# A change to a kernel

A Trainium2 kernel in Tile. Each change is traced through the code before it is run; then its result is given, and at the end why.

## The inputs

From the reference program:

~~~python
D_MODEL = 2048
BATCH = 1
SEQ = 512
DEPTH = 1
N_META = 16
ATTN_WIDTH = D_MODEL // 2
CONV_WIDTH = D_MODEL - ATTN_WIDTH
HEAD_DIM = 128
N_ATTN_HEADS = ATTN_WIDTH // HEAD_DIM
CONV_K = 3
D_FF = -(-(8 * D_MODEL) // (3 * 256)) * 256
Q_BLOCK = 128
IN_COLS = 3 * ATTN_WIDTH + 3 * CONV_WIDTH
EPS = 1e-6
kernel_name = "hymba_stickbreak_shortconv_swiglu"
_drawn_inputs = setup_inputs
def setup_inputs(seed: int = 0) -> dict:
    key = jax.random.key(seed)
    ks = jax.random.split(key, 16)
    f32 = jnp.float32
    def gain(k, shape):
        return 1.0 + 0.02 * jax.random.normal(k, shape, f32)
    return {
        "x": jax.random.normal(ks[0], (BATCH, SEQ, D_MODEL), f32),
        "meta_tokens": jax.random.normal(ks[1], (N_META, D_MODEL), f32),
        "g_mix": gain(ks[2], (DEPTH, D_MODEL)),
        "w_in": jax.random.normal(ks[3], (DEPTH, D_MODEL, IN_COLS), f32) * D_MODEL ** -0.5,
        "g_q": gain(ks[4], (DEPTH, HEAD_DIM)),
        "g_k": gain(ks[5], (DEPTH, HEAD_DIM)),
        "conv_w": jax.random.normal(ks[6], (DEPTH, CONV_K, CONV_WIDTH), f32) * CONV_K ** -0.5,
        "g_attn_out": gain(ks[7], (DEPTH, ATTN_WIDTH)),
        "g_conv_out": gain(ks[8], (DEPTH, CONV_WIDTH)),
        "w_out": jax.random.normal(ks[9], (DEPTH, D_MODEL, D_MODEL), f32) * D_MODEL ** -0.5,
        "g_ffn": gain(ks[10], (DEPTH, D_MODEL)),
        "w_gate": jax.random.normal(ks[11], (DEPTH, D_MODEL, D_FF), f32) * D_MODEL ** -0.5,
        "w_up": jax.random.normal(ks[12], (DEPTH, D_MODEL, D_FF), f32) * D_MODEL ** -0.5,
        "w_down": jax.random.normal(ks[13], (DEPTH, D_FF, D_MODEL), f32) * D_FF ** -0.5,
    }
def setup_inputs(seed=0):
    import zlib
    import numpy as np
    out = dict(_drawn_inputs(seed))
    spreads = {}
    factors = {'g_q': 8.0, 'g_k': 8.0, 'g_attn_out': 5.297, 'g_conv_out': 5.618, 'g_ffn': 5.113}
    for name, (base, spread) in spreads.items():
        noise = np.random.default_rng([zlib.crc32(name.encode()), seed]).standard_normal(out[name].shape)
        drawn = base * np.exp(spread * noise) if base else spread * noise
        out[name] = __import__('jax').numpy.asarray(drawn.astype(out[name].dtype))
    for name, factor in factors.items():
        out[name] = (out[name] * factor).astype(out[name].dtype)
    return out
~~~

## The kernel

This version passes the check below. Parts that the changes do not touch are left out, as marked.

~~~python
import math
from contextlib import ExitStack, nullcontext
import concourse.bass as bass
import concourse.tile as tile
from concourse import mybir
from concourse.masks import make_identity
from concourse._compat import with_exitstack
F32 = mybir.dt.float32
F32R = mybir.dt.float32r
AF = mybir.ActivationFunctionType
ALU = mybir.AluOpType
PSUM = bass.MemoryType.PSUM
P = 128
D = 2048
SEQ = 512
META = 16
L = META + SEQ
HEADS = 8
FF = 5632
KT = D // P
FT = FF // P
CHUNKS = (4, 6, 6, 6)
T2 = SEQ // 2
EPS = 1e-6
Q0 = [0, 112, 240, 368, 496]
@with_exitstack
def hybrid_layer(ctx: ExitStack, tc: tile.TileContext, xT, w_in, w_out, w_gu, w_down, vecs, out):
    nc = tc.nc
    ve, sc, gp, pe = nc.vector, nc.scalar, nc.gpsimd, nc.tensor
    def open_pool(name, bufs=1, **kw):
        return tc.alloc_tile_pool(name=name, bufs=bufs, reuse_waits="tile", **kw)
    keep = ctx.enter_context(tc.tile_pool(name="keep", bufs=1))
# ... lines 33 to 41 left out
    def t512(cols=SEQ, tag="t", bufs=6):
        n_tmp[0] += 1
        return tmp.tile([P, cols], F32, tag=tag, bufs=bufs, name=f"tmp{n_tmp[0]}")
    def small(name):
        return sm.tile([P, 512], F32, tag="sm", name=name)
    vec = keep.tile([P, 75], F32, name="vec")
# ... lines 48 to 53 left out
    ones = const.tile([P, P], F32, name="ones")
    ve.memset(ones, 1.0)
    one = const.tile([P, 1], F32, name="one")
# ... lines 57 to 60 left out
    ident = const.tile([P, P], F32, name="ident")
    make_identity(nc, ident)
    later = const.tile([P, P], F32, name="later")
# ... lines 64 to 67 left out
    carry = const.tile([P, P], F32R, name="carry")
    ve.tensor_copy(carry, later)
    ve.tensor_copy(carry[0:1, :], ones[0:1, :])
    ones_r = keep.tile([P, P], F32R, name="ones_r")
    ve.tensor_copy(ones_r, ones)
    later_r = const.tile([P, P], F32R, name="later_r")
    ve.tensor_copy(later_r, later)
    gq_s = const.tile([P, 1], F32, name="gq_s")
    ve.tensor_scalar(gq_s, g_q, 1.0 / math.sqrt(P), None, ALU.mult)
    acc_h = hpool.tile([P, SEQ], F32, name="acc_h")
    hpool.tile([P, 24], F32, name="pad_h")
    sw_in = sw.tile([P, 6 * 8 * P], F32, name="sw_in")
    sw_split = sw.tile([P, 6 * 8 * P], F32R, name="sw_split")
    def w_place(t, n, i):
        return t[:, i * n * P : (i + 1) * n * P]
    FIRST = ((0, 2), (2, 4), (4, 8), (8, 12), (12, 16))
    CB = 2
    OUT_TILES = [k + 8 * half for k in range(8) for half in (1, 0)]
# ... lines 86 to 95 left out
    CONV = len(pairs)
    def gate_up(f):
        return 8, [w_gu[n, f, k] for k in range(2) for n in range(2)]
    def two_down(j, n):
        return 2 * n, [
            w_down[4 * j + m : 4 * j + m + 3 : 2, k, :, : n * P].rearrange("t p c -> p t c") for k in range(2) for m in range(2)
        ]
# ... lines 103 to 111 left out
    QUADS = ("11", "12", "22", "21")
    SIX = CONV + FT + KT // 4
# ... lines 114 to 120 left out
    S_AHEAD = 2
    READ_FIRST = range(CONV + FT, SIX)
    latest, opened, put_off = [None], [None], []
    def load_first(i):
        _, a, b = pieces[i]
        at = w_place(sw_in, 8, 2 + (i + 1) % 2 * 2 + a // 8)
        raws.append(at[:, a % 8 * P : (a % 8 + b - a) * P])
        src = w_in[i % 2 * -8 + 8, a // 8][:, a % 8 * P : (a % 8 + b - a) * P]
        tc.keep_in_program_order(nc.sync.dma_start(raws[i], src))
    def quad_place(i, q):
        m = QUADS.index(q)
        return w_place(sw_in, pairs[i][0], m if i < SIX else (4 * (i - SIX) + m) % 6)
    def load_quad(i, q):
        if i < len(pairs):
            n, srcs = pairs[i]
            quads[i, q] = quad_place(i, q)
            src, dst = srcs[("11", "12", "21", "22").index(q)], quads[i, q]
            if len(src.shape) == 3:
                dst = dst.rearrange("p (t c) -> p t c", t=2)
            nc.sync.dma_start(dst, src)
    def load_wide(g, i):
        if i < len(groups_w[g]):
            wide[g, i] = w_place(sw_in, 8, i % 4)
            return nc.sync.dma_start(wide[g, i], groups_w[g][i])
        load_quad((0, CONV)[g], QUADS[i % 4])
    def load_next(i, q):
        m = QUADS.index(q)
        if i == CONV - 1:
            load_wide(1, m)
        elif i < SIX:
            load_quad(i + 1, q)
            if i + 1 == SIX and m == 3:
                load_quad(SIX + 1, QUADS[0])
        else:
            load_quad(i + 1 + (m + 2) // 4, QUADS[(m + 2) % 4])
    def split_quad(src, n, half=None, later=False):
        if half is None:
            at = (len(split_w) + 1) % (S_AHEAD + 1) * 16 * P
# ... lines 159 to 163 left out
        def low():
            latest[0] = ve.tensor_tensor(lo, src, hi.bitcast(F32), ALU.subtract)
# ... lines 166 to 169 left out
    def add_quads(i, name, a, b):
        n = pairs[i][0]
        sums[name] = w_place(sw_in, n, (4 if n == 8 else 6) + ((name == "t3") ^ i % 2))
        return ve.tensor_tensor(sums[name], a, b, ALU.add)
    def add_t3(i, b):
        t3 = add_quads(i, "t3", b["12"], b["22"])
        if i == CONV + 1:
            tc.keep_in_program_order(t3)
        load_next(i, "12")
    def add_last(i, b):
        ve.tensor_tensor(sums["t2"], sums["t2"], b["21"], ALU.add)
        load_next(i, "21")
    FIRST_ORDER = (5, 0, 1, 2, 3, 4, 6)
    def prepare():
        kind, i, s = pieces[len(split_w)]
        with tc.high_priority():
# ... lines 186 to 203 left out
                    def rest():
                        low()
                        if i - 1 == CONV:
                            add_quads(i, "t1", b["11"], b["12"])
                        load_next(i, "11")
# ... lines 209 to 232 left out
            elif s == 5:
                split_quad(b["21"], n)
                if not swapped:
                    add_last(i, b)
            else:
                if swapped:
                    with tc.issue_after(latest[0].ins):
                        add_last(i, b)
                split_quad(sums["t2"], n)
                if i + 1 == SIX:
                    load_quad(SIX + 1, QUADS[1])
    def next_w():
        ahead = max(min(n_first, used[0] + 6), used[0] + 1 + S_AHEAD)
        if used[0] < n_first:
            ahead = min(ahead, n_first + 1)
        while len(split_w) < min(len(pieces), ahead):
            if n_first < len(split_w) <= n_first + S_AHEAD:
                with tc.issue_after(read_q0[3].ins):
                    prepare()
            else:
                prepare()
        used[0] += 1
        return split_w[used[0] - 1]
    waiting = []
    def after(k_tiles, work):
        waiting.append([k_tiles, work])
    def tick():
        for w in waiting:
            w[0] -= 1
        while any(w[0] <= 0 for w in waiting):
            w = next(w for w in waiting if w[0] <= 0)
            waiting.remove(w)
            w[1]()
    def product_steps(parts, acts, n):
        k, last = 0, n - 1
        while k <= last:
            hi, lo = next_w()
            ws = [(hi[:, a : a + P], lo[:, a : a + P]) for a in range(0, hi.shape[-1], P)]
            for n_part, (ps, a, b) in enumerate(parts):
                for i, (wh, wl) in enumerate(ws):
                    ah, al = acts[k + i]
                    pe.matmul(ps, wh, ah[:, a:b], start=k + i == 0, stop=False)
                    for w, x in ((wl, ah), (wh, al)) if used[0] <= n_first else ((wh, al), (wl, ah)):
                        pe.matmul(ps, w, x[:, a:b], start=False, stop=k + i == last and x is (al if used[0] <= n_first else ah))
                    if (n_part * len(ws) + i + 1) % len(parts) == 0:
                        tick()
            k += len(ws)
            yield
    def product(parts, acts):
        for _ in product_steps(parts, acts, len(acts)):
            pass
    def split(hi, lo, src, eng=ve):
        return sc.copy(hi, src), eng.tensor_tensor(lo, src, hi.bitcast(F32), ALU.subtract)
    def rsqrt(dst, v, n, y=None, t=None, eng=ve, times=None):
        y = t512(n, "r", 3) if y is None else y
        t = t512(n, "r", 3) if t is None else t
        sc.activation(y[:, :n], v, AF.Ln)
        sc.activation(y[:, :n], y[:, :n], AF.Exp, scale=-0.5)
        last = sc.activation(t[:, :n], y[:, :n], AF.Square)
        if times is not None:
            eng.tensor_tensor(y[:, :n], y[:, :n], times, ALU.mult)
        eng.scalar_tensor_tensor(t[:, :n], t[:, :n], -0.5, v, ALU.mult, ALU.mult)
        eng.scalar_tensor_tensor(dst, t[:, :n], 1.5, y[:, :n], ALU.add, ALU.mult)
        return last
    def square_sum(acc, src, first, s=None, eng=gp):
        if first:
            sc.activation(acc, src, AF.Square)
        else:
            s = t512(src.shape[-1], "r", 3)[:, : src.shape[-1]] if s is None else s
            sc.activation(s, src, AF.Square)
            eng.tensor_tensor(acc, acc, s, ALU.add)
    dram = ctx.enter_context(tc.tile_pool(name="dram", bufs=1, space=bass.MemoryType.DRAM))
    accp = open_pool("accp")
    xpool = open_pool("xpool", KT, side="right")
    H = L // 2
    n_tiles = [npool.tile([P, 2, L + 48], F32R, name=f"n{k}")[:, :, 40:] for k in range(KT)]
    n_parts = [[t[:, part] for part in range(2)] for t in n_tiles]
    npool.tile([P, 52], F32, name="pad_n")
    n_hl = []
    accs = [rpool.tile([P, L], F32, name=f"acc_x{i}") for i in range(2)]
    acc = accs[0]
    ms, r, eps_r2, r2 = accs[1], rpool.tile([P, L], F32, name="r"), accs[1], acc
    def x_scale():
        ve.tensor_tensor(acc, acc, accs[1], ALU.add)
        for a in (0, H):
            ps = small(f"ssx{a}")
            pe.matmul(ps[:, :H], ones, acc[:, a : a + H], start=True, stop=True)
            ve.tensor_scalar(ms[:, a : a + H], ps[:, :H], 1.0 / D, EPS, ALU.mult, ALU.add)
        rsqrt(r, ms, L)
        gp.tensor_scalar(eps_r2, ms, EPS, 0.0, ALU.mult, ALU.add)
        gp.tensor_tensor(r2, r, r, ALU.mult)
    xts = []
    def load_x(k):
        xts.append(xpool.tile([P, L], F32, tag="xt", name=f"xt{k}"))
        nc.sync.dma_start(xts[k], xT[k])
    def split_x(k):
        nh, nl = (t[:, :L] for t in n_parts[k])
        g = g_mix[:, k : k + 1]
        sc.activation(nh, xts[k], AF.Copy, scale=g)
        ve.scalar_tensor_tensor(nl, xts[k], g, nh.bitcast(F32), ALU.mult, ALU.subtract)
        n_hl.append((nh, nl))
    def square_x(k):
        if k < 2:
            sc.activation(accs[k], xts[k], AF.Square)
        else:
            s = t512(L, "r", 3)
            sc.activation(s, xts[k], AF.Square)
            ve.tensor_tensor(accs[k % 2], accs[k % 2], s, ALU.add)
    def flat(ps):
        return ps.rearrange("p a b -> p (a b)")[:, T2 : T2 + L]
    def parts_of_all(ps):
        return [(ps[:, 0, T2:], 0, T2), (ps[:, 1, : L - T2], T2, L)]
    def two(t):
        return t.rearrange("p (a b) -> p a b", a=2)
    def read_qk(ps, g, cols):
        raw = t512(L, "e", 2)[:, :cols]
        s = t512(L, "e2", 2)[:, :cols]
        sc.activation(s, ps, AF.Square)
        last = sc.activation(raw, ps, AF.Copy, scale=g)
        return raw, s, cols, last
    pk0 = pp.tile([P, 2, 512], F32, tag="pp", name="pk0")
    pq0 = pp.tile([P, 2, 512], F32, tag="pp", name="pq0")
# ... lines 355 to 358 left out
    for a, b in FIRST:
# ... lines 360 to 363 left out
        for k in range(max(a, 1), b):
            load_x(k)
    with tc.high_priority(1 << 20):
        for i in range(2):
            tc.keep_in_program_order(load_wide(0, i))
    for a, b in FIRST:
        for k in range(a, b):
# ... lines 371 to 374 left out
    for k in range(6):
        square_x(k)
    with tc.issue_after(read_k0[3].ins):
        for k in range(6, KT):
            square_x(k)
    after(16, x_scale)
    xpool.release()
    apool = open_pool("apool", side="right")
    kns = [apool.tile([P, 640], F32, name=f"kn{i}") for i in range(1)]
    for t in kns:
        gp.memset(t[:, L:640], 0.0)
    for tag, n in (("kh", 384), ("kl", 384), ("sh", L), ("sl", L), ("qn", SEQ), ("qh", SEQ), ("ql", SEQ), ("bh", 288), ("bl", 288), ("sp", 1344)):
        apool.tile([P, n], F32 if tag in ("qn", "sp") else F32R, tag=tag, name=f"first_{tag}")
    accp.tile([P, 48], F32, name="pad_acc")
    acc_c = accp.tile([P, SEQ], F32, name="acc_c")
    acc_a = accp.tile([P, SEQ], F32, name="acc_a")
    stpool = open_pool("stpool")
    N = T2 + 2
    C0 = META - 2
    mix_dram = dram.tile([P, 4, 8, 2 * N], F32R, name="mix_dram")
    MIX_AT = (1, 2, 0, 3)
    xpool2 = open_pool("xpool2")
    oa_dram = [dram.tile([P, 2, SEQ], F32R, name=f"oa_dram{h}") for h in range(HEADS)]
    def stage(name):
        return stpool.tile([P, 4 * N], F32R, tag="st_o", bufs=2, name=name)
    xs = {}
    def load_mix(k):
        xs[k] = xpool2.tile([P, 4, N], F32, tag="x", name=f"x_mix{k}")
        for m in range(4):
            at = C0 + m % 2 * T2
            tc.keep_in_program_order(nc.sync.dma_start(xs[k][:, m], xT[k + m // 2 * 8][:, at : at + N]))
    def mix_x(k):
        x = xs[k]
        for i in range(2):
            sc.activation(x[:, 2 * i : 2 * i + 2], x[:, 2 * i : 2 * i + 2], AF.Copy, scale=g_mix[:, k + 8 * i : k + 8 * i + 1])
        a0, a1, b0, b1 = (x[:, m] for m in range(4))
        ve.tensor_tensor(b1, b1, a1, ALU.subtract)
        ve.tensor_tensor(a1, a0, a1, ALU.subtract)
        ve.scalar_tensor_tensor(a0, b1, -1.0, a0, ALU.mult, ALU.subtract)
        ve.scalar_tensor_tensor(b0, a0, -1.0, b0, ALU.mult, ALU.subtract)
        for m in (2, 0):
            st = stage(f"st_x{k}_{m}").rearrange("p (a b n) -> p a b n", a=2, b=2)
            split(st[:, :, 0], st[:, :, 1], x[:, m : m + 2])
            gp.dma_start(mix_dram[:, 2 - m : 4 - m, k], st.rearrange("p a b n -> p a (b n)"))
    def qk_norm(read, dst, parts_of, name):
        raw, s, cols = read[:3]
        sh = apool.tile([P, L], F32R, tag="sh", name=f"sh_{name}")[:, :cols]
        sl = apool.tile([P, L], F32R, tag="sl", name=f"sl_{name}")[:, :cols]
        cuts = [(0, cols)] if cols == SEQ else [(0, T2), (T2, L)]
        split(sh, sl, s)
        def finish():
            v = t512(L, "v", 2)[:, :cols]
            for a, b in cuts:
                q = small(f"ss_{name}{a}")[:, : b - a]
                pe.matmul(q, ones_r, sh[:, a:b], start=True, stop=False)
                pe.matmul(q, ones_r, sl[:, a:b], start=False, stop=True)
                ve.scalar_tensor_tensor(
                    v[:, a:b], q, 1.0 / P, eps_r2[:, L - cols + a : L - cols + b], ALU.mult, ALU.add
                )
            rsqrt(dst, v, cols, times=raw)
            hi, lo, n = parts_of
            split(hi, lo, dst[:, :n])
        return finish
    SEG = [(0, 512), (512, 912), (912, 1344)]
    def head(h):
        if h:
            pk = pp.tile([P, 2, 512], F32, tag="pp", name=f"pk{h}")
            product(parts_of_all(pk), n_hl)
        read = read_qk(flat(pk), g_k, L) if h else read_k0
        kn = kns[0]
        kh = apool.tile([P, 384], F32R, tag="kh", name=f"kh{h}")
        kl = apool.tile([P, 384], F32R, tag="kl", name=f"kl{h}")
        after(8 if h else 19, qk_norm(read, kn[:, :L], (kh, kl, 384), f"k{h}"))
        if h:
            load_mix(h - 1)
            pq = pp.tile([P, 2, 512], F32, tag="pp", name=f"pq{h}")
            product([(pq[:, 0, :], META, L)], n_hl)
        read = read_qk(pq[:, 0, :], gq_s, SEQ) if h else read_q0
        qn = apool.tile([P, SEQ], F32, tag="qn", name=f"qn{h}")
        qh = apool.tile([P, SEQ], F32R, tag="qh", name=f"qh{h}")
        ql = apool.tile([P, SEQ], F32R, tag="ql", name=f"ql{h}")
        after(9 if h else 22, qk_norm(read, qn, (qh, ql, SEQ), f"q{h}"))
        pv = pp.tile([P, 2, 512], F32, tag="pp", name=f"pv{h}")
        product(parts_of_all(pv), n_hl)
        vt = t512(L, "e", 2)
        with tc.high_priority(0 if h else 1 << 20):
            ve.tensor_tensor(vt[:, :L], flat(pv), r, ALU.mult)
        after(6 if h else 15, lambda: attend(h, kn, kh, kl, qn, qh, ql, vt))
    def attend(h, kn, kh, kl, qn, qh, ql, vt):
        ta, tb = small(f"va{h}"), small(f"vb{h}")
        for b in range(4):
            pe.transpose(ta[:, b * P : (b + 1) * P], vt[:, b * P : (b + 1) * P], ident)
        pe.transpose(tb[:16, :P], vt[:, 512:L], ident)
        vh = apool.tile([P, 384], F32R, tag="vh", name=f"vh{h}")
        vl = apool.tile([P, 384], F32R, tag="vl", name=f"vl{h}")
        v32 = apool.tile([P, 256], F32, tag="v32", name=f"v32{h}")
        split(vh, vl, ta[:, :384])
        ve.tensor_copy(v32[:, :P], ta[:, 384:512])
        ve.tensor_copy(v32[:16, P:], tb[:16, :P])
        zs = {}
        for b in (2, 1, 0):
            zs[b] = z = small(f"z{h}_{b}")
            kk, q0 = slice(b * P, (b + 1) * P), Q0[b]
            n = SEQ - q0
            pe.matmul(z[:, :n], kh[:, kk], qh[:, q0:], start=True, stop=False)
            pe.matmul(z[:, :n], kh[:, kk], ql[:, q0:], start=False, stop=False)
            pe.matmul(z[:, :n], kl[:, kk], qh[:, q0:], start=False, stop=True)
            if b == 2:
                pe.matmul(z[:, 272:416], kn[:, 384:512], qn[:, 368:], start=True, stop=True)
                pe.matmul(z[:, 416:432], kn[:, 512:640], qn[:, 496:], start=True, stop=True)
        lw = apool.tile([P, 1344], F32, tag="lw", name=f"lw{h}")
        sp = apool.tile([P, 1344], F32, tag="sp", name=f"sp{h}")
        lb = apool.tile([P, 1344], F32, tag="lb", name=f"lb{h}")
        def causal(t, s):
            regions = {0: [(0, 112, 16)], 1: [(0, P, 0)], 2: [(0, P, 0), (272, 400, 0), (416, 432, 0)]}
            for a, b, base in regions[s]:
                v = t[:, SEG[s][0] + a : SEG[s][0] + b]
                gp.affine_select(
                    out=v, in_=v, pattern=[[1, b - a]], compare_op=ALU.is_gt, fill=0.0,
                    base=base, channel_multiplier=-1,
                )
        hl, ws = [None] * 3, [None] * 3
        for s in (2, 1, 0):
            a, b = SEG[s]
            z = zs[s][:, : b - a]
            sc.activation(lw[:, a:b], z, AF.Abs)
            sc.activation(lw[:, a:b], lw[:, a:b], AF.Exp, scale=-1.0)
            sc.activation(lw[:, a:b], lw[:, a:b], AF.Ln, bias=one[:, 0:1])
            ve.scalar_tensor_tensor(sp[:, a:b], z, 0.0, lw[:, a:b], ALU.max, ALU.add)
            ve.scalar_tensor_tensor(lb[:, a:b], z, 0.0, lw[:, a:b], ALU.min, ALU.subtract)
            causal(sp, s)
            th = apool.tile([P, b - a], F32R, tag=f"th{s}", name=f"sph{h}_{s}")
            tl = apool.tile([P, b - a], F32R, tag=f"tl{s}", name=f"spl{h}_{s}")
            split(th, tl, sp[:, a:b])
            hl[s] = (th, tl)
            if s == 2:
                late = lw[:, a : a + 288]
                ve.tensor_copy(late[:, :P], sp[:, 1184:1312])
                ve.tensor_tensor(late[:, P:144], sp[:, 1312:1328], sp[:, 1328:1344], ALU.add)
                gp.memset(late[:, 144:272], 0.0)
                ve.tensor_copy(late[:, 272:], sp[:, 1328:1344])
                bh = apool.tile([P, 288], F32R, tag="bh", name=f"bh{h}")
                bl = apool.tile([P, 288], F32R, tag="bl", name=f"bl{h}")
                split(bh, bl, late)
            else:
                gp.memset(lw[0:1, a : a + Q0[s + 1] - Q0[s]], 0.0)
        def sums(s):
            a, b = SEG[s]
            th, tl = hl[s]
            c = small(f"c{h}_{s}")
            if s == 2:
                pe.matmul(c[:, :432], later_r, th, start=True, stop=False)
                pe.matmul(c[:, :432], later_r, tl, start=False, stop=False)
                pe.matmul(c[:, P:416], ones_r, bh, start=False, stop=False)
                pe.matmul(c[:, P:416], ones_r, bl, start=False, stop=True)
            else:
                pe.matmul(c[:, : b - a], carry, th, start=True, stop=False)
                pe.matmul(c[:, : b - a], carry, tl, start=False, stop=True)
            if s:
                n, (a0, b0) = SEQ - Q0[s], SEG[s - 1]
                th, tl = hl[s - 1]
                ve.tensor_tensor(lw[0:1, b0 - n : b0], c[0:1, :n], sp[0:1, a : a + n], ALU.add)
                split(th[0:1, :], tl[0:1, :], lw[0:1, a0:b0])
                after(6, lambda: sums(s - 1))
            ve.tensor_tensor(lb[:, a:b], lb[:, a:b], c[:, : b - a], ALU.subtract)
            sc.activation(lw[:, a:b], lb[:, a:b], AF.Exp)
            causal(lw, s)
            n = (512, 400, 272)[s]
            th = apool.tile([P, b - a], F32R, tag=f"th{s}", name=f"wh{h}_{s}")
            tl = apool.tile([P, b - a], F32R, tag=f"tl{s}", name=f"wl{h}_{s}")
            split(th[:, :n], tl[:, :n], lw[:, a : a + n])
            ws[s] = (th[:, :n], tl[:, :n])
            if s == 0:
                after(11, lambda: mix(ws))
        def mix(ws):
            o = small(f"o{h}")
# ... lines 551 to 558 left out
            g = g_att[:, h : h + 1]
            st = stage(f"st_o{h}")[:, : 2 * SEQ].rearrange("p (a b) -> p a b", a=2)
            hi = sc.activation(st[:, 0], o, AF.Copy, scale=g)
            lo = ve.scalar_tensor_tensor(st[:, 1], o, g, st[:, 0].bitcast(F32), ALU.mult, ALU.subtract)
            square_sum(acc_a, o, h == 0, eng=ve)
            gp.dma_start(oa_dram[h], st)
            if h < HEADS - 1:
                with tc.issue_after(hi.ins), tc.issue_after(lo.ins):
                    mix_x(h)
        after(14, lambda: sums(2))
    for h in range(HEADS):
        head(h)
    def token_scale(acc, dst, count, name, work, eng=ve, in_order=False):
        sh, sl, v, y, t = work
        with tc.high_priority(1 << 20 if in_order else 0):
            split(sh, sl, acc, eng)
            ps = small(f"ss_{name}")
            first_sum = pe.matmul(ps, ones_r, sh, start=True, stop=False)
            if in_order:
                tc.keep_in_program_order(first_sum)
            pe.matmul(ps, ones_r, sl, start=False, stop=True)
        ve.tensor_scalar(v, ps, 1.0 / count, EPS, ALU.mult, ALU.add)
        return rsqrt(dst, v, SEQ, y, t, eng)
    def cu_product(name):
        ps = pp.tile([P, 2, 512], F32, tag="pp", name=name)
        product([(ps[:, t, :N], C0 + t * T2, C0 + t * T2 + N) for t in range(2)], n_hl)
        return ps
    def conv3(y, cu, j):
        sc.activation(y, cu[:, :SEQ], AF.Copy, scale=cw[:, 3 * j : 3 * j + 1])
        for t in (1, 2):
            ve.scalar_tensor_tensor(y, cu[:, t : t + SEQ], cw[:, 3 * j + t : 3 * j + t + 1], y, ALU.mult, ALU.add)
    def gated(p, j, y, gb, s):
        ve.tensor_tensor(p, y, gb, ALU.mult)
        square_sum(acc_c, p, j == 0, s, ve)
        sc.activation(p, p, AF.Copy, scale=g_cnv[:, j : j + 1])
    load_mix(7)
    after(19, lambda: mix_x(7))
    pc = cu_product("pc0")
    cu0 = t512(L, "e", 2)[:, : SEQ + 2]
    ve.tensor_tensor(cu0[:, :T2], pc[:, 0, :T2], r2[:, C0 : C0 + T2], ALU.mult)
    ve.tensor_tensor(cu0[:, T2:], pc[:, 1, :N], r2[:, C0 + T2 :], ALU.mult)
    pu = cu_product("pu0")
    ve.tensor_tensor(cu0[:, :T2], pu[:, 0, :T2], cu0[:, :T2], ALU.mult)
    ve.tensor_tensor(cu0[:, T2:], pu[:, 1, :N], cu0[:, T2:], ALU.mult)
    y0 = t512(L, "e2", 2)[:, :SEQ]
    conv3(y0, cu0, 0)
    pb = pp.tile([P, 2, 512], F32, tag="pp", name="pb0")
    product([(pb[:, 0, :], META, L)], n_hl)
    gb0 = t512(L, "v", 2)[:, :SEQ]
    ve.tensor_tensor(gb0, pb[:, 0, :], r[:, META:], ALU.mult)
    assert not waiting
    apool.release()
    xpool2.release()
    stpool.release()
    ocpool = open_pool("ocpool")
    def oc_slot(i, dt, name):
        return ocpool.tile([P, SEQ], dt, tag=f"oc{i}", name=name)
    OC_ORDER = (0, 1, 2, 3, 4, 5, 7, 6)
    ocf = {0: oc_slot(0, F32, "p0")}
    gated(ocf[0], 0, y0, gb0, t512(L, "r", 3)[:, :SEQ])
    tmp.release()
    const.release()
    mixp = open_pool("mixp")
    mixed = [[mixp.tile([P, 4, 2, N], F32R, name=f"mixed{i}_{m}") for m in range(2)] for i in (1, 2, 3)]
    for i, t in enumerate(mixed):
        for m in range(2):
            with tc.high_priority(1 << 20):
                load = gp.dma_start(t[m].rearrange("p k a n -> p k (a n)"), mix_dram[:, MIX_AT[i], 4 * m : 4 * m + 4])
                if i or m:
                    tc.keep_in_program_order(load)
    ctmp = open_pool("ctmp", side="right")
    def raw_block(kh, th, a=0, n=N):
        at = C0 + th * T2 + a
        return lambda part, k: n_parts[k + 8 * kh][part][:, at : at + n]
    def mixed_block(t, a=0, n=N):
        return lambda part, k: t[k // 4][:, k % 4, part, a : a + n]
    def last_block(a=0, n=N):
        return lambda part, k: n_parts[k][part][:, C0 + N + a : C0 + N + a + n]
    def conv_acts(a=0, n=N):
        return [
            raw_block(0, 0, a, n),
            *(mixed_block(t, a, n) for t in mixed),
            last_block(a, n),
            raw_block(1, 0, a, n),
            raw_block(1, 1, a, n),
        ]
    CN = SEQ + 2
    gb1 = oc_slot(7, F32, "gb1")
    pb = pp.tile([P, 2, 512], F32, tag="pp", name="pb1")
    product([(pb[:, 0, :], META, L)], n_hl)
    ve.tensor_tensor(gb1, pb[:, 0, :], r[:, META:], ALU.mult)
    sm.release()
    pp.release()
    xyz = open_pool("xyz", 2, space=PSUM)
    sm = open_pool("sm2", 1, space=PSUM)
    for k in range(8):
        tc.keep_in_program_order(gp.dma_start(n_tiles[k][:, :, C0 + N : C0 + 2 * N], mix_dram[:, MIX_AT[3], k].rearrange("p (a n) -> p a n", a=2)))
    sides_c = ctmp.tile([P, 3, N], F32, name="sides_c")
    def wide_product(parts, acts):
        hi, lo = next_w()
        for ps, a, b in parts:
            for n, (k, ah, al) in enumerate(acts):
                kk = slice(k * P, (k + 1) * P)
                pe.matmul(ps, hi[:, kk], ah[:, a:b], start=n == 0, stop=False)
                pe.matmul(ps, hi[:, kk], al[:, a:b], start=False, stop=False)
                pe.matmul(ps, lo[:, kk], ah[:, a:b], start=False, stop=n == 7)
                if b == SEQ:
                    tick()
    def block_product(ps, act, start):
        hi, lo = next_w()
        i = pieces[used[0] - 1][1]
        m = max(1, ps.shape[-1] // T2)
        cols = ps.shape[-1] // m
        n = pairs[i][0] // m
        for j in range(m):
            p, skip = ps[:, j * cols : (j + 1) * cols], m > 1 or not start
            for k in range(n):
                kk = slice((j * n + k) * P, (j * n + k + 1) * P)
                ah, al = act(0, k), act(1, k)
                opening = pe.matmul(p, hi[:, kk], ah, start=start and j == k == 0, stop=False, skip_group_check=skip)
                if j == k == 0:
                    tc.keep_in_program_order(opening)
                pe.matmul(p, hi[:, kk], al, start=False, stop=False, skip_group_check=skip)
                pe.matmul(p, lo[:, kk], ah, start=False, stop=k == n - 1, skip_group_check=skip)
    between = []
    def go_between():
        if between:
            with tc.high_priority(), tc.issue_after(latest[0].ins):
                between.pop(0)()
    def pair_product(acts, cols, out2, side, fifth=None):
        i = pieces[used[0]][1]
        def bank(name):
            return xyz.tile([P, 512], F32, tag=name, name=f"{name}{i}")[:, :cols]
        def read_out(dst, src):
            with tc.high_priority(1 << 20 if i in (CONV, CONV + 1) else 0):
                sc.copy(dst, src)
        y, z, x = bank("y"), bank("z"), bank("x")
        p1, p5, u2 = side
# ... lines 697 to 712 left out
        while put_off:
            with tc.high_priority(), tc.issue_after(opened[0].ins):
                put_off.pop()()
        if fifth:
            fifth()
        if not first:
            block_product(y, acts[5], True)
        return y, lambda: (block_product(x, acts[6], False), x)[1]
    def conv_pair(j):
        u = ctmp.tile([P, CN], F32, tag="cu", bufs=2, name=f"cu{j}")
        y, last = pair_product(conv_acts(), N, [u[:, t * T2 : t * T2 + N] for t in range(2)], [sides_c[:, t] for t in range(3)])
        ve.tensor_tensor(u, u, r2[:, C0:], ALU.mult)
        c = sides_c[:, 0, :T2]
        ve.tensor_tensor(c, y[:, :T2], c, ALU.add)
        ve.tensor_tensor(u[:, :T2], u[:, :T2], c, ALU.mult)
        x = last()
        ve.tensor_tensor(u[:, T2:], x, u[:, T2:], ALU.mult)
        ocf[j] = ctmp.tile([P, SEQ], F32, tag="work0", name="y6") if j == 6 else oc_slot(min(j, 6), F32, f"y{j}")
        conv3(ocf[j], u, j)
    def gate_pair(j):
        b1 = ctmp.tile([P, CN], F32, tag="cu", bufs=2, name=f"b{j}")[:, :SEQ]
        b0 = ctmp.tile([P, CN], F32, name=f"b{j - 1}", tag="b0")[:, :SEQ]
        y, last = pair_product(conv_acts(2, T2), T2, [b1[:, t * T2 : (t + 1) * T2] for t in range(2)], [sides_c[:, t, :T2] for t in range(3)])
        ve.tensor_tensor(b1, b1, r[:, META:], ALU.mult)
        gated(ocf[j], j, ocf[j], b1, b1)
        c = sides_c[:, 0, :T2]
        ve.tensor_tensor(c, y, c, ALU.add)
        ve.tensor_tensor(b0[:, :T2], c, r[:, META : META + T2], ALU.mult)
        x = last()
        ve.tensor_tensor(b0[:, T2:], x, r[:, META + T2 :], ALU.mult)
        gated(ocf[j - 1], j - 1, ocf[j - 1], b0, b0)
    def scale_a():
        w = [ctmp.tile([P, SEQ], F32, tag=f"work{i}", name=f"work_a{i}") for i in range(3)]
        token_scale(acc_a, acc_a, 1024, "a", (oc_slot(6, F32R, "acc_hi"), oc_slot(7, F32R, "acc_lo"), *w))
    for j in range(1, HEADS):
        conv_pair(j)
        if j == 1:
            gated(ocf[1], 1, ocf[1], gb1, gb1)
        elif j == 2:
            scale_a()
        elif j % 2:
            gate_pair(j)
    mixp.release()
    oapool = open_pool("oapool")
    oa_all = [oapool.tile([P, 4, 2, SEQ], F32R, name=f"oa{i}") for i in range(2)]
    for h in range(HEADS):
        gp.dma_start(oa_all[h // 4][:, h % 4], oa_dram[h])
    oc_hi = oapool.tile([P, HEADS, SEQ], F32R, name="oc_hi")
    oc_lo = {}
    for j, i in zip(OC_ORDER, (7, 0, 1, 2, 3, 4, 5, 6)):
        oc_lo[j] = oc_slot(i, F32R, f"oc_lo{j}")
        split(oc_hi[:, j], oc_lo[j], ocf[j])
    ctmp.release()
    rpool.release()
    npool.release()
    oa = [(h, oa_all[h // 4][:, h % 4, 0], oa_all[h // 4][:, h % 4, 1]) for h in range(HEADS)]
    oc = [(j, oc_hi[:, j], oc_lo[j]) for j in OC_ORDER]
    fpool = open_pool("fpool", side="right")
    hbuf = open_pool("hbuf", side="right")
    def slots(pool, dt, m, n, name, **kw):
        c = 2 * m * n * T2
        t = pool.tile([P, c + 64], dt, name=name, **kw)
        t = t[:, 4 : 4 + c].rearrange("p (s a k t) -> p s a k t", s=m, a=2, k=n)
        return [t[:, s] for s in range(m)]
    def slot(pool, dt, n, tag, name):
        return slots(pool, dt, 1, n, name, tag=tag)[0]
    def pad(pool, n):
        pool.tile([P, n // 4], F32, name=f"pad_{pool.name}")
# ... lines 781 to 784 left out
    fx = {i: dram.tile([P, 2, 8, T2], F32R, name=f"fx{i}") for i in (4, 6)}
    def wide_tmp(tag, dt=F32, bufs=1):
        n_tmp[0] += 1
        return hbuf.tile([P, SEQ], dt, tag=tag, bufs=bufs, name=f"w{n_tmp[0]}")
    def scale_c():
        w = (wide_tmp("st", F32R, 2), wide_tmp("st", F32R, 2), t2, wide_tmp("h", bufs=2), t1)
        token_scale(acc_c, acc_c, 1024, "c", w)
    t1, t2 = (w_place(sw_in, 8, 5)[:, n * SEQ : (n + 1) * SEQ] for n in range(2))
    def load_f(s, n):
        for part in range(2):
            gp.dma_start(acts[s][:, part, :n], fx[s][:, part, :n], max_dma_last_dim=4096)
    ps_out = []
    def out_tile():
        i = len(ps_out)
        ps_out.append([[(xyz.tile([P, 512], F32, tag=t, name=f"po{i}{t}"), 0, SEQ)] for t in ("x", "z")])
        if i == KT - 1:
            z, y = ps_out[i][1][0][0], xyz.tile([P, 512], F32, tag="y", name=f"po{i}y")
            ps_out[i][1] = [(y[:, T2:], T2, SEQ), (z[:, :T2], 0, T2)]
    after(3, scale_c)
    for _ in range(2):
        out_tile()
    for part in range(2):
        for i in range(2):
            wide_product(ps_out[i][part], (oa, oc)[part])
    for i, j in enumerate(OUT_TILES):
        hj = wide_tmp("h", bufs=2)
        gp.dma_start(hj, xT[j][:, META:])
        if 0 < i < KT - 1:
            out_tile()
            for part in range(2):
                wide_product(ps_out[i + 1][part], (oa, oc)[part])
        if i == KT - 2:
            oapool.release()
            ocpool.release()
            fp = open_pool("fp")
            pad(fp, 64)
            sides = fp.tile([P, 3 * T2], F32, name="sides")
            rings_p = {0: open_pool("ring_0")}
            pad(rings_p[0], 32)
            rings, n_ring, ring = {}, [6], {}
            groups = {0: (0, 1), 1: (1, 2), 3: (1, 1), 4: (1, 1), 5: (1, 1), 6: (2, 1), 7: (2, 5)}
            def new_places(i):
                p, m = groups[i]
                for n, t in enumerate(slots(rings_p[p], F32R, m, 6, f"ring{i}", tag=f"ring{i}")):
                    ring[i + n] = t
            def ring_place():
                n_ring[0] += 1
                return ring[(n_ring[0] - 1) % 12]
            new_places(0)
            fpool_last = open_pool("fpool_last")
            for s in (4, 6):
                acts[s] = slot(fpool_last, F32R, 8, f"f{s}", f"f{s}")
            with tc.high_priority(1 << 20):
                load_f(4, 7)
        ps = ps_out[i]
        half, k = divmod(j, 8)
        if half == 1:
            src = hbuf.tile([P, 6, T2], F32, tag="src", name=f"src{k}")
        def residual(eng):
            ve.tensor_tensor(t1, ps[0][0][0], acc_a, ALU.mult)
            eng.tensor_tensor(hj, hj, t1, ALU.add)
            for o, a, b in ps[1]:
                ve.tensor_tensor(t2[:, a:b], o, acc_c[:, a:b], ALU.mult)
                eng.tensor_tensor(hj[:, a:b], hj[:, a:b], t2[:, a:b], ALU.add)
                blks = src[:, 2 * half + a // T2 : 2 * half + b // T2]
                sc.activation(blks, hj[:, a:b].rearrange("p (a t) -> p a t", t=T2), AF.Copy, scale=g_ffn[:, j : j + 1])
                if a:
                    late_block()
        def split_f(s, i):
            split(acts[s][:, 0, k], acts[s][:, 1, k], src[:, i])
        def late_block():
            ve.tensor_tensor(src[:, 4], src[:, 3], src[:, 1], ALU.subtract)
            split_f(1, 4)
        def third_block():
            ve.scalar_tensor_tensor(src[:, 4], src[:, 4], -1.0, src[:, 0], ALU.mult, ALU.subtract)
            split_f(2, 4)
        def fourth_block():
            ve.scalar_tensor_tensor(src[:, 5], src[:, 4], -1.0, src[:, 2], ALU.mult, ALU.subtract)
            if i < KT - 1:
                ve.tensor_tensor(src[:, 1], src[:, 0], src[:, 1], ALU.subtract)
            split_f(3, 5)
        def fifth_block():
            ve.tensor_tensor(src[:, 1], src[:, 0], src[:, 1], ALU.subtract)
            split_f(4, 1)
            square_sum(acc_h, hj, False, wide_tmp("h", bufs=2), ve)
            hbuf.release()
            nonlocal apool
            apool = open_pool("apool")
        if i == KT - 1:
            with tc.high_priority(1 << 20):
                residual(ve)
                split_f(0, 0)
            between.extend([third_block, fourth_block, fifth_block])
        else:
            residual(gp if half else ve)
            if half:
                split_f(5, 2)
            else:
# ... lines 883 to 885 left out
                fourth_block()
            st = two(wide_tmp("st", F32R, 2))
            split(st[:, 0], st[:, 1], src[:, 3 if half else 1])
            gp.dma_start(fx[6 if half else 4][:, :, k], st)
            if i == KT - 2:
                with tc.high_priority(1 << 20):
                    load_f(6, 8)
        if i < KT - 1:
            square_sum(acc_h, hj, i == 0, t1)
        (gp if i < KT - 1 else nc.sync).dma_start(out[j], hj)
    assert not waiting
    acts = [acts[s] for s in range(7)]
    def ffn_pair(acts, c1, c2, fifth=None):
        cols = c1.shape[-1]
        side = [sides[:, n * T2 : n * T2 + cols] if cols == T2 or not n else c2[:, 2 - n] for n in range(3)]
        views = [lambda part, k, t=t: t[:, part, k] for t in acts]
        y, last = pair_product(views, cols, [c2[:, t] for t in range(2)], side, fifth)
        ve.tensor_tensor(c1[:, 0], y, side[0], ALU.add)
        return last()
    gu_pool = open_pool("gu_pool", 2)
    def h_scale():
        w = apool.tile([P, 5, SEQ], F32R, tag="s5", name="work_r")
        a, b = apool.tile([P, 2, SEQ], F32, tag="odd", name="work_a"), apool.tile([P, SEQ], F32, tag="even", name="work_b")
        last = token_scale(acc_h, acc_h, D, "h", (w[:, 0], w[:, 1], a[:, 0], a[:, 1], b), ve, True)
        with tc.issue_after(last.ins):
            sc.preload_act_table_set("silu_and_others")
    r_h = two(acc_h)
    fd = [[dram.tile([P, 2, n, T2], F32R, name=f"fd{c}_{s}") for s in range(7)] for c, n in enumerate(CHUNKS)]
    at = [(c, k) for c, n in enumerate(CHUNKS) for k in range(n)]
    def store_acts(blks, n, slots, kp):
        t = apool.tile([P, 2, n, T2], F32R, tag=f"s{n}", name=f"s{kp}_{n}")
        split(t[:, 0], t[:, 1], blks)
        c, k = at[kp]
        for i, s in enumerate(slots):
            if kp < FT // 2 - 1:
                gp.dma_start(fd[c][s][:, :, k], t[:, :, i])
            else:
                nc.sync.dma_start(fd[c][s][:, :, k].bitcast(F32), t[:, :, i].bitcast(F32))
    even = [None]
    def gate(f, g1, u1, x):
        if f < 2 * CHUNKS[0]:
# ... lines 927 to 930 left out
        if f % 2 == 0:
            even[0] = even_f = apool.tile([P, 3, T2], F32, tag="even", name=f"even{f}")
# ... lines 933 to 935 left out
        else:
            even_f = even[0]
            odd = apool.tile([P, 5, T2], F32, tag="odd", name=f"odd{f}")
# ... lines 939 to 943 left out
    def load_acts(c, s):
        if c < len(CHUNKS):
            n = CHUNKS[c]
            if c:
                rings[c, s] = ring_place()[:, :, :n]
            elif s:
                rings[c, s] = slot(first, F32R, n, f"first{s}", f"first{s}")
            else:
                rings[c, s] = ring[0][:, :, :n]
            for part in range(2):
                gp.dma_start(rings[c, s][:, part], fd[c][s][:, part], max_dma_last_dim=3072)
    for f in range(FT):
        g1 = gu_pool.tile([P, 2, T2], F32, tag="c1", name=f"g{f}")
        u1 = gu_pool.tile([P, 2, T2], F32, tag="c2", name=f"u{f}")
        x = ffn_pair(acts, g1, u1, None if f else h_scale)
        if f < FT - 1:
            gate(f, g1, u1, x)
        if f == 2 * CHUNKS[0] + 1:
            load_acts(0, 0)
    fpool.release()
    first = open_pool("ring_first", side="right")
    with tc.high_priority(1 << 20):
        for s in range(1, 7):
            load_acts(0, s)
    d_first = first.tile([P, 4, SEQ], F32, name="d_first")
    pad(first, 11936 - 8192)
    gate(FT - 1, g1, u1, x)
    apool.release()
    gu_pool.release()
    fpool_last.release()
    cpool = open_pool("cpool")
    d = cpool.tile([P, 4, SEQ], F32, name="d")
# ... lines 976 to 978 left out
    def add_down(j, c):
        gp.dma_start(two(out[j]), c, accum_op=ALU.add)
    def part(c, n):
        return c[:, :, n * T2 : (n + 1) * T2]
# ... lines 983 to 1038 left out
def kernel(**inputs):
# ... lines 1040 to 1042 left out
    def a(name):
        return np.asarray(inputs[name])
    def tiles(w, rows):
        k, n = w.shape
        t = w.reshape(k // rows, rows // P, P, n // P, P).transpose(3, 0, 2, 1, 4)
        return np.ascontiguousarray(t).reshape(n // P, k // rows, P, rows)
    def cols(v):
        return v.reshape(-1, P).T
    xT = np.concatenate([a("meta_tokens"), a("x")[0]], axis=0).T
# ... lines 1052 to 1075 left out
    args = [nc.dram_tensor(n, v.shape, mybir.dt.from_np(v.dtype), kind="ExternalInput").ap() for n, v in arrays.items()]
    out = nc.dram_tensor("out_T", (KT, P, SEQ), F32, kind="ExternalOutput").ap()
# ... lines 1078 to 1083 left out
~~~

## The check

Each version is built for the chip and then run in the instruction-level simulator with its race detector on. The run must end, and the outputs must be finite and agree with the reference within bounds. A version can fail by a data race, a semaphore race, a deadlock, NaN or inf, wrong values, a read of memory that it has not written, or a refusal by the build. The simulator fills memory that was never written with NaN and refuses most reads of bytes that still belong to an earlier tile. Tile gives a tile its slot at its first write; tiles of one tag take their slots in the order in which the code first writes them, while other ready work may be reordered; a deadlock over slots is found when the kernel is built. The race detector takes semaphore waits and drains, with what follows from them, as order. Queue order serves between TensorE's matmuls and transposes, except in the row-tile case below; on another engine it does not order a compute instruction's write after an earlier compute instruction's read, whatever the distance. It also counts as data races, when nothing orders them, two engines on one PSUM bank and 32-partition quadrant, reads included; two matmuls from different row tiles of one tiling mode into one bank and quadrant; and two Pool instructions in which different Q7 cores both read or both write the same 16 partitions, the cores being counted from each operand's start partition. A wait on an engine's compute instruction covers its earlier compute instructions. Most reads of SBUF or PSUM bytes last written under another tensor's name are refused, padding included.

## Change 1, to the kernel above

~~~diff
--- before.py
+++ after.py
@@ -383,15 +383,24 @@
     kns = [apool.tile([P, 640], F32, name=f"kn{i}") for i in range(1)]
     for t in kns:
         gp.memset(t[:, L:640], 0.0)
-    for tag, n in (("kh", 384), ("kl", 384), ("sh", L), ("sl", L), ("qn", SEQ), ("qh", SEQ), ("ql", SEQ), ("bh", 288), ("bl", 288), ("sp", 1344)):
-        apool.tile([P, n], F32 if tag in ("qn", "sp") else F32R, tag=tag, name=f"first_{tag}")
+    apool.tile([P, 1344], F32, tag="sp", name="first_sp")
     accp.tile([P, 48], F32, name="pad_acc")
     acc_c = accp.tile([P, SEQ], F32, name="acc_c")
     acc_a = accp.tile([P, SEQ], F32, name="acc_a")
-    stpool = open_pool("stpool")
     N = T2 + 2
     C0 = META - 2
-    mix_dram = dram.tile([P, 4, 8, 2 * N], F32R, name="mix_dram")
+    mpool = open_pool("mpool")
+    def host(m, name):
+        return mpool.tile([P, 8 * N + (48 if m == 0 else 0)], F32R, tag=f"m{m}", name=name)
+    hosts = [host(m, f"host{m}") for m in range(2)]
+    lent = {}
+    for t, row in zip(hosts, ((("kh", 384), ("kl", 384), ("sh", L), ("sl", L)), (("qh", SEQ), ("ql", SEQ), ("bh", 288), ("bl", 288)))):
+        at = 0
+        for tag, n in row:
+            lent[tag] = t[:, at : at + n]
+            at += n
+    stpool = open_pool("stpool")
+    mix_dram = [dram.tile([P, 4, 4, 2 * N], F32R, name=f"mix_dram{m}") for m in range(2)]
     MIX_AT = (1, 2, 0, 3)
     xpool2 = open_pool("xpool2")
     oa_dram = [dram.tile([P, 2, SEQ], F32R, name=f"oa_dram{h}") for h in range(HEADS)]
@@ -415,14 +424,17 @@
         for m in (2, 0):
             st = stage(f"st_x{k}_{m}").rearrange("p (a b n) -> p a b n", a=2, b=2)
             split(st[:, :, 0], st[:, :, 1], x[:, m : m + 2])
-            gp.dma_start(mix_dram[:, 2 - m : 4 - m, k], st.rearrange("p a b n -> p a (b n)"))
-    def qk_norm(read, dst, parts_of, name):
+            gp.dma_start(mix_dram[k // 4][:, 2 - m : 4 - m, k % 4], st.rearrange("p a b n -> p a (b n)"))
+    def qk_norm(read, dst, parts_of, name, late=False):
         raw, s, cols = read[:3]
-        sh = apool.tile([P, L], F32R, tag="sh", name=f"sh_{name}")[:, :cols]
-        sl = apool.tile([P, L], F32R, tag="sl", name=f"sl_{name}")[:, :cols]
+        sh, sl = (lent[t][:, :cols] for t in ("sh", "sl"))
+        dst = raw if dst is None else dst
         cuts = [(0, cols)] if cols == SEQ else [(0, T2), (T2, L)]
-        split(sh, sl, s)
+        if not late:
+            split(sh, sl, s)
         def finish():
+            if late:
+                split(sh, sl, s)
             v = t512(L, "v", 2)[:, :cols]
             for a, b in cuts:
                 q = small(f"ss_{name}{a}")[:, : b - a]
@@ -435,6 +447,7 @@
             hi, lo, n = parts_of
             split(hi, lo, dst[:, :n])
         return finish
+    selected = [None]
     SEG = [(0, 512), (512, 912), (912, 1344)]
     def head(h):
         if h:
@@ -442,18 +455,15 @@
             product(parts_of_all(pk), n_hl)
         read = read_qk(flat(pk), g_k, L) if h else read_k0
         kn = kns[0]
-        kh = apool.tile([P, 384], F32R, tag="kh", name=f"kh{h}")
-        kl = apool.tile([P, 384], F32R, tag="kl", name=f"kl{h}")
+        kh, kl = lent["kh"], lent["kl"]
         after(8 if h else 19, qk_norm(read, kn[:, :L], (kh, kl, 384), f"k{h}"))
         if h:
             load_mix(h - 1)
             pq = pp.tile([P, 2, 512], F32, tag="pp", name=f"pq{h}")
             product([(pq[:, 0, :], META, L)], n_hl)
         read = read_qk(pq[:, 0, :], gq_s, SEQ) if h else read_q0
-        qn = apool.tile([P, SEQ], F32, tag="qn", name=f"qn{h}")
-        qh = apool.tile([P, SEQ], F32R, tag="qh", name=f"qh{h}")
-        ql = apool.tile([P, SEQ], F32R, tag="ql", name=f"ql{h}")
-        after(9 if h else 22, qk_norm(read, qn, (qh, ql, SEQ), f"q{h}"))
+        qn, qh, ql = read[0], lent["qh"], lent["ql"]
+        after(9 if h else 22, qk_norm(read, None, (qh, ql, SEQ), f"q{h}", not h))
         pv = pp.tile([P, 2, 512], F32, tag="pp", name=f"pv{h}")
         product(parts_of_all(pv), n_hl)
         vt = t512(L, "e", 2)
@@ -489,7 +499,7 @@
             regions = {0: [(0, 112, 16)], 1: [(0, P, 0)], 2: [(0, P, 0), (272, 400, 0), (416, 432, 0)]}
             for a, b, base in regions[s]:
                 v = t[:, SEG[s][0] + a : SEG[s][0] + b]
-                gp.affine_select(
+                selected[0] = gp.affine_select(
                     out=v, in_=v, pattern=[[1, b - a]], compare_op=ALU.is_gt, fill=0.0,
                     base=base, channel_multiplier=-1,
                 )
@@ -513,8 +523,7 @@
                 ve.tensor_tensor(late[:, P:144], sp[:, 1312:1328], sp[:, 1328:1344], ALU.add)
                 gp.memset(late[:, 144:272], 0.0)
                 ve.tensor_copy(late[:, 272:], sp[:, 1328:1344])
-                bh = apool.tile([P, 288], F32R, tag="bh", name=f"bh{h}")
-                bl = apool.tile([P, 288], F32R, tag="bl", name=f"bl{h}")
+                bh, bl = lent["bh"], lent["bl"]
                 split(bh, bl, late)
             else:
                 gp.memset(lw[0:1, a : a + Q0[s + 1] - Q0[s]], 0.0)
@@ -607,10 +616,20 @@
     gb0 = t512(L, "v", 2)[:, :SEQ]
     ve.tensor_tensor(gb0, pb[:, 0, :], r[:, META:], ALU.mult)
     assert not waiting
+    def mixed_view(t):
+        return t[:, : 8 * N].rearrange("p (k a n) -> p k a n", k=4, a=2)
+    def load_mixed(t, i, m):
+        with tc.high_priority(1 << 20):
+            return gp.dma_start(t.rearrange("p k a n -> p k (a n)"), mix_dram[m][:, MIX_AT[i]])
+    mixed = [[mixed_view(host(m, f"mixed1_{m}")) for m in range(2)]]
+    with tc.issue_after(selected[0].ins):
+        for m in range(2):
+            load_mixed(mixed[0][m], 0, m)
     apool.release()
     xpool2.release()
     stpool.release()
     ocpool = open_pool("ocpool")
+    ocpool.tile([P, 48], F32, name="pad_oc")
     def oc_slot(i, dt, name):
         return ocpool.tile([P, SEQ], dt, tag=f"oc{i}", name=name)
     OC_ORDER = (0, 1, 2, 3, 4, 5, 7, 6)
@@ -619,13 +638,12 @@
     tmp.release()
     const.release()
     mixp = open_pool("mixp")
-    mixed = [[mixp.tile([P, 4, 2, N], F32R, name=f"mixed{i}_{m}") for m in range(2)] for i in (1, 2, 3)]
-    for i, t in enumerate(mixed):
+    mixed += [[mixp.tile([P, 4, 2, N], F32R, name=f"mixed{i}_{m}") for m in range(2)] for i in (2, 3)]
+    for i in (1, 2):
         for m in range(2):
-            with tc.high_priority(1 << 20):
-                load = gp.dma_start(t[m].rearrange("p k a n -> p k (a n)"), mix_dram[:, MIX_AT[i], 4 * m : 4 * m + 4])
-                if i or m:
-                    tc.keep_in_program_order(load)
+            load = load_mixed(mixed[i][m], i, m)
+            if i > 1 or m:
+                tc.keep_in_program_order(load)
     ctmp = open_pool("ctmp", side="right")
     def raw_block(kh, th, a=0, n=N):
         at = C0 + th * T2 + a
@@ -652,7 +670,7 @@
     xyz = open_pool("xyz", 2, space=PSUM)
     sm = open_pool("sm2", 1, space=PSUM)
     for k in range(8):
-        tc.keep_in_program_order(gp.dma_start(n_tiles[k][:, :, C0 + N : C0 + 2 * N], mix_dram[:, MIX_AT[3], k].rearrange("p (a n) -> p a n", a=2)))
+        tc.keep_in_program_order(gp.dma_start(n_tiles[k][:, :, C0 + N : C0 + 2 * N], mix_dram[k // 4][:, MIX_AT[3], k % 4].rearrange("p (a n) -> p a n", a=2)))
     sides_c = ctmp.tile([P, 3, N], F32, name="sides_c")
     def wide_product(parts, acts):
         hi, lo = next_w()
@@ -754,9 +772,14 @@
             gate_pair(j)
     mixp.release()
     oapool = open_pool("oapool")
-    oa_all = [oapool.tile([P, 4, 2, SEQ], F32R, name=f"oa{i}") for i in range(2)]
+    oa_at = []
+    for m in range(2):
+        t = host(m, f"oa{m}")[:, : 4 * SEQ].rearrange("p (h a b) -> p h a b", h=2, a=2)
+        oa_at += [t[:, h] for h in range(2)]
+    oa_last = oapool.tile([P, 4, 2, SEQ], F32R, name="oa_last")
+    oa_at += [oa_last[:, h] for h in range(4)]
     for h in range(HEADS):
-        gp.dma_start(oa_all[h // 4][:, h % 4], oa_dram[h])
+        gp.dma_start(oa_at[h], oa_dram[h])
     oc_hi = oapool.tile([P, HEADS, SEQ], F32R, name="oc_hi")
     oc_lo = {}
     for j, i in zip(OC_ORDER, (7, 0, 1, 2, 3, 4, 5, 6)):
@@ -765,7 +788,7 @@
     ctmp.release()
     rpool.release()
     npool.release()
-    oa = [(h, oa_all[h // 4][:, h % 4, 0], oa_all[h // 4][:, h % 4, 1]) for h in range(HEADS)]
+    oa = [(h, oa_at[h][:, 0], oa_at[h][:, 1]) for h in range(HEADS)]
     oc = [(j, oc_hi[:, j], oc_lo[j]) for j in OC_ORDER]
     fpool = open_pool("fpool", side="right")
     hbuf = open_pool("hbuf", side="right")
@@ -816,6 +839,7 @@
         if i == KT - 2:
             oapool.release()
             ocpool.release()
+            mpool.release()
             fp = open_pool("fp")
             pad(fp, 64)
             sides = fp.tile([P, 3 * T2], F32, name="sides")
~~~

### Trace

1. Hunks in order.
- `first_*` placeholders: only `sp` stays in `apool`. `mpool` (tags `m0`, `m1`, one slot each) opens between `accp` and `stpool`; `lent` cuts kh, kl, sh, sl from `host0` and qh, ql, bh, bl from `host1`. `mix_dram` becomes two DRAM tiles.
- `mix_x`: store index `[k // 4]`, `k % 4`.
- `qk_norm`: lent sh/sl, `dst=None` means `raw`, `late` moves the split.
- `head`: `qn = read[0]`, an "e" slot.
- `causal`: records the last select.
- `attend`: bh/bl lent.
- Before `apool.release()`: `mixed1_0/1` take `m0`/`m1` and are loaded.
- `pad_oc`; `mixp` holds four tiles instead of six.
- `n_tiles` loads use the new DRAM index.
- `oa0`, `oa1` take `m0`/`m1`; `oa_last` is in `oapool`.
- `mpool.release()` follows `ocpool.release()`.

2. Do the lent pieces fit? N = 258, so `8 * N` = 2064 elements, and m0 has 2112. Row 0 is 384+384+528+528 = 1824; row 1 is 512+512+288+288 = 1600. The pieces are disjoint and of dtype F32R, as before. `kh[:, kk]` for b = 2 ends at 384. `bh` is 288 wide, as `c[:, P:416]` needs. No lent view is read past its end.

3. Is sh/sl overwritten before k's sums are read? Formerly each was a new tile; now program order decides.
- Head 0: k splits at the call, and its finish is at tick 19. For q, `late` is `not h` = True, so its split is inside finish at tick 22. The four ss matmuls of k are traced three ticks before q writes sh.
- Head 1: product pk(1) covers ticks 17 to 32, so q0's finish (22) precedes k1's split, made after pk(1). k1 finishes 8 ticks into pq(1), which has 16; q1's split comes after pq(1) and its finish 9 ticks into pv(1).
- Head 7: same spacing; q7 finishes inside pv(7).
Each overwrite follows the readers in program order, and Tile orders writes after reads in one tile. This one holds.

4. Are kh, kl, qh, ql overwritten before `attend` reads them? attend(0) fires 15 ticks after pv(0), at tick 31; kh is next written at pq(1) tick 8, overall tick 40. For h ≥ 1, attend fires at pk(h+1) tick 6, while kh is written in pq(h+1). qh is written later still, in pv(h+1). For bh, attend(h) writes and `after(14, lambda: sums(2))` reads; the next attend is 48 ticks later in the steady state (attend(1) is 39 ticks after attend(0)). All reads precede the next writes.

5. Does `raw` survive as qn? `rsqrt(dst, v, cols, times=raw)` first forms y·raw, then writes raw from t and y. The last instruction reads y, which the instruction that read raw wrote, so its wait covers that read. Values equal the old qn. `qn[:, 368:]` is 144 columns and `qn[:, 496:]` is 16, both inside 512.

6. Can the "e" slots (two) lock up? First writes run raw_k, raw_q, vt per head. At head 0 both slots are taken, and vt0 needs raw_k0, freed by k0's finish at tick 19. That finish depends on `eps_r2` from `x_scale` (tick 16), not on vt0. raw_k(1) comes after pk(1), tick 32; its slot comes from raw_q0 or vt0, both last read in attend(0), tick 31. In later heads attend(h) is at pk(h+1) tick 6, before raw_k(h+1). After head 7, `cu0` follows pc0's 16 ticks while attend(7) is at tick 6. "e2" holds s_q0 until tick 22, and s_k1 is written after tick 32. No reader waits for a later "e" writer.

7. Who writes the mixed data? m = 2 stores rows 0:2 and m = 0 rows 2:4, for k % 4 = 0..3, into both DRAM tiles; k = 0..6 come from `mix`, and 7 from `after(19, ...)`. `assert not waiting` stands before `load_mixed`, so all stores and all host readers are already traced. Selectors: list positions 0, 1, 2 give `MIX_AT` 1, 2, 0, as before. Shapes: `[P, 4, 516]` on both sides; the `n_tiles` load takes `[P, 516]` split into a = 2.

8. May the load into `mixed1_0` race with host0? The same tag has one slot, so the first DMA write awaits host0's accessors. `issue_after(selected[0].ins)` names a Pool select and the DMA issues from Pool; the select does not need the load, so no cycle. The Trainium skill's DMA page says a DMA depending on another needs its completion semaphore; Tile places that for the tracked DRAM tiles, so queue order is not relied upon.

9. Does `oa` read well? oa0 holds h 0–1, oa1 h 2–3, oa_last h 4–7. Each host view is 4·512 = 2048 ≤ 2064, and each `oa_at[h]` is `[P, 2, 512]`, matching `oa_dram[h]`. The load waits for the mixed1 readers through the tag. Reads name oa0, written in full by its own DMAs; the 16 (or 64) tail elements are not read.

10. Pool nesting: left side runs accp, mpool, then stpool and xpool2, later ocpool, mixp, oapool. Releases go in reverse, and mpool goes after ocpool, so `fp` starts where it did. At i = KT−2 the products for tile KT−1 are already traced, so no oa reader follows the release.

11. Space. Attention: apool loses 3936 elements (15744 bytes), mpool adds 4176 (16704), net +960 bytes. Convolution: 33024+16704+192 against 49536, +384. Output: 32768+16704+192 against 49152, +512. The attention total from printed tiles is about 221 KB, but some pools and the scratch reserve are left out, so the margin cannot be formed. Growth is under 1 KiB.

12. Engines: no compute instruction moves to another engine; DMAs touch only SBUF and DRAM; new operands are 4-byte and start at element multiples, as the Trainium skill's SBUF page asks. PSUM use is unchanged.

13. Weighing: no fault followed to an end. The riskiest new access is the shared sh/sl overwrite at head 0, closed by `if late: split(sh, sl, s)` at tick 22 after k's finish at 19. The remaining doubt is the unseen space margin. The forecast is that the version passes.

Verdict before the run: it passes the check (chance of passing: 83 in 100).

### Result

The version passed the check.

## Why change 1 passed

A near version deadlocked:

~~~text
DeadlockException: Deadlock detected!
Tile oa0_6481 (needed by I-6486, InstDMACopy from kernel.py::776) is waiting for a slot of tag 'm0' of pool 'mpool' (bufs=1); all of that tag's slots are held by oa0_6480.
Tile oa1_6483 (needed by I-6488, InstDMACopy from kernel.py::776) is waiting for a slot of tag 'm1' of pool 'mpool' (bufs=1); all of that tag's slots are held by oa1_6482.
Tile w123_6759 (needed by I-6760, InstDMACopy from kernel.py::828) is waiting for a slot of tag 'h' of pool 'hbuf' (bufs=2); all of that tag's slots are held by w119_6661, w121_6677.
If the tiles on a line above must be live at the same time, raise bufs= for their tag or give some of them another tag.
[cut]
~~~

From that version to this one:

~~~diff
--- before.py
+++ after.py
@@ -426,11 +426,14 @@
             split(st[:, :, 0], st[:, :, 1], x[:, m : m + 2])
             gp.dma_start(mix_dram[k // 4][:, 2 - m : 4 - m, k % 4], st.rearrange("p a b n -> p a (b n)"))
-    def qk_norm(read, dst, parts_of, name):
+    def qk_norm(read, dst, parts_of, name, late=False):
         raw, s, cols = read[:3]
         sh, sl = (lent[t][:, :cols] for t in ("sh", "sl"))
         dst = raw if dst is None else dst
         cuts = [(0, cols)] if cols == SEQ else [(0, T2), (T2, L)]
-        split(sh, sl, s)
+        if not late:
+            split(sh, sl, s)
         def finish():
+            if late:
+                split(sh, sl, s)
             v = t512(L, "v", 2)[:, :cols]
             for a, b in cuts:
@@ -461,5 +464,5 @@
         read = read_qk(pq[:, 0, :], gq_s, SEQ) if h else read_q0
         qn, qh, ql = read[0], lent["qh"], lent["ql"]
-        after(9 if h else 22, qk_norm(read, None, (qh, ql, SEQ), f"q{h}"))
+        after(9 if h else 22, qk_norm(read, None, (qh, ql, SEQ), f"q{h}", not h))
         pv = pp.tile([P, 2, 512], F32, tag="pp", name=f"pv{h}")
         product(parts_of_all(pv), n_hl)
@@ -770,5 +773,8 @@
     mixp.release()
     oapool = open_pool("oapool")
-    oa_at = [host(m, f"oa{m}")[:, : 4 * SEQ].rearrange("p (h a b) -> p h a b", h=2, a=2)[:, h] for m in range(2) for h in range(2)]
+    oa_at = []
+    for m in range(2):
+        t = host(m, f"oa{m}")[:, : 4 * SEQ].rearrange("p (h a b) -> p h a b", h=2, a=2)
+        oa_at += [t[:, h] for h in range(2)]
     oa_last = oapool.tile([P, 4, 2, SEQ], F32R, name="oa_last")
     oa_at += [oa_last[:, h] for h in range(4)]
~~~

The place most likely to break is the refilling of the one-slot tags `m0` and `m1` for the attention outputs. The passing code calls `t = host(m, f"oa{m}")` once per m and appends both views with `oa_at += [t[:, h] for h in range(2)]`. Heads 0 and 1 therefore share one tile, and heads 2 and 3 share the other.

The near version called `host(m, f"oa{m}")` inside the comprehension, for every h. That makes four tiles for two slots. The message names the pairs: `oa0_6481` waits for the slot held by `oa0_6480`, and `oa1_6483` for the one held by `oa1_6482`, both with `bufs=1`.

The first tile of each pair cannot be released, because every `wide_product` over `oa` reads all eight heads and the list is used for all sixteen output tiles. Later products still need head 0, while the first product already needs head 1, whose load waits for the slot. The rule is in the message: tiles live at the same time need `bufs=` or different tags. The third line, `w123_6759`, is likely a consequence of stalled output tiles; the message is cut.

The build stopped, so no program reached a chip.

The other delicate sharing, sh and sl at head 0, holds because q's split runs inside `finish` under `if late:`, after k's sums.

The trace in hindsight. Step 3 closes the sh/sl sharing correctly: k0 finishes at tick 19 and q0 splits at tick 22. Steps 8 and 9 reach the host refills, and the sizes recount: 4·512 = 2048 within 2064. However, step 9 does not say that `host` must be called once per m, which is the line the near run turns on, so that risk was closed only in passing.

Step 11's differences recount to +960, +384 and +512 bytes. Its total of "about 221 KB" is not derived there and depends on left-out pools; the pass settles that the layout fits. Step 6's claim on the head-0 "e" slots rests on left-out lines, and the pass shows no slot deadlock.

To carry over. When a change places tiles in a pool tag with one slot, count the calls that create tiles of that tag, loops and comprehensions included, and check that no two of those tiles are needed by the same later products. Views of one tile share the slot; repeated calls do not.
